# A change to a kernel

A Trainium2 kernel in Tile. Each change is traced through the code before it is run; then its result is given, and at the end why.

## The inputs

From the reference program:

~~~python
D_MODEL = 1024
BATCH = 1
SEQ = 256
DEPTH = 2
CHUNK = 64
N_A_LAYERS = DEPTH // 2
N_B_LAYERS = DEPTH - N_A_LAYERS
N_DENSE_FFN = (DEPTH + 1) // 2
N_MOE_FFN = DEPTH // 2
DEEPNORM_ALPHA = (2.0 * DEPTH) ** 0.25
DEEPNORM_BETA = (8.0 * DEPTH) ** -0.25
LN_EPS = 1e-5
RET_HEADS = 4
RET_QK_DIM = D_MODEL // RET_HEADS
RET_V_WIDTH = 2 * D_MODEL
RET_V_DIM = RET_V_WIDTH // RET_HEADS
RET_IN_WIDTH = 2 * D_MODEL + 2 * RET_V_WIDTH
ROPE_BASE = 10000.0
SB_HEADS = 16
SB_HEAD_DIM = D_MODEL // SB_HEADS
SB_QBLOCK = 128
D_FF = 2816
N_EXPERTS = 8
TOP_K = 2
D_EXPERT = 3584
D_MIX = D_MODEL
ATTN_WIDTH = D_MIX // 2
ATTN_HEAD_DIM = 64
ATTN_HEADS = ATTN_WIDTH // ATTN_HEAD_DIM
DILATED_PATTERNS = ((128, 1), (512, 4), (2048, 16))
ROPE_THETA = 10000.0
MLSTM_WIDTH = D_MIX - ATTN_WIDTH
MLSTM_HEADS = 4
MLSTM_HEAD_DIM = MLSTM_WIDTH // MLSTM_HEADS
MLSTM_CHUNK = 128
MLSTM_CONV = 5
PROJ_COLS = 3 * ATTN_WIDTH + 4 * MLSTM_WIDTH + 4 * MLSTM_HEADS
FFN_CONV = 3
def setup_inputs(seed=0):
    out = dict(first_inputs(seed))
    for name, value in second_inputs(seed + 1).items():
        if name != "x":
            out[name + "_2"] = value
    return out
def setup_inputs(seed=0):
    import zlib
    import numpy as np
    out = dict(_drawn_inputs(seed))
    spreads = {}
    factors = {'mlstm_conv_b_2': 2.986, 'mlstm_head_g_2': 2.669, 'ffn_post_g_2': 3.598}
    for name, (base, spread) in spreads.items():
        noise = np.random.default_rng([zlib.crc32(name.encode()), seed]).standard_normal(out[name].shape)
        drawn = base * np.exp(spread * noise) if base else spread * noise
        out[name] = __import__('jax').numpy.asarray(drawn.astype(out[name].dtype))
    for name, factor in factors.items():
        out[name] = (out[name] * factor).astype(out[name].dtype)
    return out
~~~

## The kernel

This version passes the check below. Parts that the changes do not touch are left out, as marked.

~~~python
import math
from contextlib import ExitStack
import numpy as np
import concourse.bass as bass
import concourse.tile as tile
from concourse import mybir
from concourse._compat import with_exitstack
F32 = mybir.dt.float32
F32R = mybir.dt.float32r
BF = mybir.dt.bfloat16
I32 = mybir.dt.int32
U32 = mybir.dt.uint32
AF = mybir.ActivationFunctionType
OP = mybir.AluOpType
PSUM = bass.MemoryType.PSUM
S, D = 256, 1024
# ... lines 17 to 22 left out
FT = 22
E = 8
SL = 7
UNIT = 2048
class Stream:
    def __init__(self, nc, pool, pairs, raws, units):
        self.nc, self.pool, self.units, self.pairs = nc, pool, units, pairs
        self.free = [(pool, "raw%d" % i, len(units)) for i in range(raws)]
# ... lines 31 to 34 left out
        self.free = slots + self.free
# ... lines 36 to 42 left out
    def load(self):
        s = self.slot()
        if s is None or self.n_load >= len(self.units):
# ... lines 46 to 51 left out
    def split_h(self):
# ... lines 53 to 56 left out
        self.nc.scalar.activation(h, self.rt[i][0], AF.Copy)
# ... lines 58 to 60 left out
    def split_l(self):
# ... lines 62 to 68 left out
        eng.tensor_tensor(l, r, h.bitcast(F32), op=OP.subtract)
# ... lines 70 to 74 left out
    def advance(self):
        while self.split_h():
            self.split_l()
        while self.split_l():
            pass
        while self.load():
            pass
# ... lines 82 to 95 left out
def half(f):
    return slice(f * 512, f * 512 + 512)
class Net:
# ... lines 99 to 107 left out
        self.ps = pool("ps", 1, space=PSUM)
        ctx.enter_context(tc.manual_schedule())
    def prepare(self, units):
        self.W = Stream(self.nc, self.ring, self.PAIRS, self.RAWS, units)
    def psA(self):
        return self.ps.tile([128, 2, 512], F32, tag="A", name="pa", bufs=2)
    def psP(self, shape, dt=F32):
        return self.ps.tile(shape, dt, tag="P", name="pp", bufs=4)
# ... lines 116 to 121 left out
    def consts(self):
# ... lines 123 to 126 left out
        self.slot = self.load(gl, a["c_slot"], [128, 128], "slot")
# ... lines 128 to 135 left out
        nc.gpsimd.tensor_tensor(self.wr[:, :, E:], wr, self.wr[:, :, :E].bitcast(F32), op=OP.subtract)
# ... lines 137 to 150 left out
    def split(self, h, l, src, eng=None):
        self.nc.scalar.activation(h, src, AF.Copy)
        (eng or self.nc.vector).tensor_tensor(l, src, h.bitcast(F32), op=OP.subtract)
# ... lines 154 to 159 left out
    def projA(self):
        h, l = self.get8()
        ps = self.psP([128, 2, S])
# ... lines 163 to 173 left out
    def projB(self):
        w = self.get8()
        ps = self.psP([128, 2, 256])
# ... lines 177 to 180 left out
    def out_unit(self, acc, w, yh, yl, u, t, first, last):
        h, l = (x.rearrange("p (k c) -> p k c", k=2) for x in w)
        s = tok(t)
        for kk in range(2):
            k = 2 * u + kk
            for i, (x, ww) in enumerate(((yh, h), (yh, l), (yl, h))):
                for f in range(2):
                    self.nc.tensor.matmul(acc[:, f, :], lhsT=x[:, k, s], rhs=ww[:, kk, half(f)],
                                          start=(first and kk == 0 and i == 0), stop=(last and kk == 1 and i == 2))
    def proj_out(self, yh, yl, n, joint):
        accs = [self.psA(), self.psA()]
        m = 4
        for u in range(n - m):
            w = self.W.get()
            for t in range(2):
                self.out_unit(accs[t], w, yh, yl, u, t, u == 0, False)
            self.W.done()
            self.W.advance()
        self.tail(accs, [(yh, yl, u) for u in range(n - m, n)], n == m, joint)
    def tail(self, accs, items, first, joint, hooks=()):
        m = len(items)
        ws = [self.W.get() for _ in range(m)]
        for i, (yh, yl, u) in enumerate(items):
            if i < len(hooks):
                hooks[i]()
            self.out_unit(accs[0], ws[i], yh, yl, u, 0, first and i == 0, i == m - 1)
        self.W.advance()
        joint.stats(0, accs[0])
        accs[1] = accs[1] or self.psA()
        for i, (yh, yl, u) in enumerate(items):
            self.out_unit(accs[1], ws[i], yh, yl, u, 1, first and i == 0, i == m - 1)
# ... lines 212 to 214 left out
            if i in (0, m - 2):
                self.W.advance()
        joint.stats(1, accs[1])
        if joint.order[-1] is not None:
            self.W.advance()
    def head(self, joint, n=4):
        ws, ps = [], []
        for i in range(n):
# ... lines 223 to 225 left out
            ps.append(self.psP([128, 2, 256]))
            self.tokB(ps[i], ws[i], 0)
        self.W.pool_of = (0, 1)
# ... lines 229 to 232 left out
    def features(self, first, n, pool):
        nc, last = self.nc, None
        def copied(ps):
            x = pool.tile([128, 2, 256], F32, tag="fl", name="fl", bufs=2)
            nc.scalar.activation(x, ps, AF.Copy)
            return x
        def flip(x):
            pt = self.psP([128, 2, S])
# ... lines 241 to 245 left out
        for ps in first:
            x = copied(ps)
            if last is not None:
# ... lines 249 to 251 left out
        ps = self.projA()
# ... lines 253 to 256 left out
    def rstd(self, var, eps, scale, n=1, tag="rs"):
        sd = self.small(n, tag + "_sd")
        self.nc.scalar.activation(sd, var, AF.Sqrt, bias=eps, scale=scale)
# ... lines 260 to 262 left out
    def start(self):
        nc, a = self.nc, self.a
        self.xh, self.xl = self.new_xT()
        W = self.W
# ... lines 267 to 269 left out
        for p in range(4):
            s = half(p)
            nc.sync.dma_start(xr[:, s], a["xT"][:, s])
            nc.sync.dma_start(t[:, s], W.units[0][:, s])
        for p in range(4):
            s = half(p)
            self.split(fh[:, s], fl[:, s], xr[:, s])
            self.split(h[:, s], l[:, s], t[:, s])
        W.ht[0] = (h, l)
        W.free += [sx, sw]
        W.n_load = W.n_h = W.n_l = 1
        W.advance()
        nc.sync.dma_start(self.new_x(), a["x"])
    def rotary(self, ps, out, cos, sin, scale, pool):
# ... lines 284 to 286 left out
        for t, cs in ((t1, cos), (t2, sin)):
            nc.vector.scalar_tensor_tensor(t, ps, scale, cs[:, None, :].to_broadcast([128, 2, S]),
                                           op0=OP.mult, op1=OP.mult)
        nc.gpsimd.tensor_tensor(out[:, 0, :], t1[:, 0, :], t2[:, 1, :], op=OP.subtract)
        nc.gpsimd.tensor_tensor(out[:, 1, :], t2[:, 0, :], t1[:, 1, :], op=OP.add)
    def retention(self):
        nc, tc, a = self.nc, self.tc, self.a
        W = self.W
        with tc.tile_pool(name="r1", bufs=1) as p, tc.tile_pool(name="r2", bufs=2) as w:
# ... lines 296 to 302 left out
            def scores(h):
                ps = self.psP([128, 384])
# ... lines 305 to 310 left out
                nc.vector.tensor_tensor(sc[:, h, :], ps, dec[:, h, :], op=OP.mult)
            on = {}
            def pv(h, t):
                ps = self.psP([128, 512])
                vs = half(h)
# ... lines 316 to 320 left out
                st = self.sm.tile([128, 6], F32, tag="st1", name="st1")
                nc.vector.bn_stats(st, ps)
                mv = self.small(2, "mv")
                nc.vector.bn_aggr(mv, st)
                r = self.rstd(mv[:, 1:2], self.eps_ln, 1.0)
                on[h, t] = w.tile([128, 512], F32, tag="wk", name="on")
                nc.vector.tensor_scalar(on[h, t], ps, mv[:, 0:1], r, op0=OP.subtract, op1=OP.mult)
            def tr(h, t):
                o = on.pop((h, t))
                ps = self.psP([128, 4, 128])
                for j in range(4):
                    nc.tensor.transpose(ps[:, j, :], o[:, tok(j)], self.ident)
                nc.scalar.activation(onT[:, 4 * h:4 * h + 4, tok(t)], ps, AF.Copy)
            for i in range(2):
                for h in range(RH):
                    ps = self.projA()
                    self.rotary(ps, qk[:, i, h], cs[:, 0, :], cs[:, 1, :], 1.0, w)
                    W.advance()
            nc.scalar.preload_act_table_set("sqrt_and_others")
            todo = []
            for h in range(RH):
                for u in range(2):
                    ps = self.projB()
                    c = h * 512 + u * 256
                    nc.scalar.activation(v[:, :, c:c + 256], ps, AF.Copy)
# ... lines 346 to 355 left out
                    W.advance()
# ... lines 357 to 360 left out
            yh = p.tile([128, 16, S], F32R, tag="b0", name="yh")
            yl = p.tile([128, 16, S], F32R, tag="b1", name="yl")
            for j in range(8):
# ... lines 364 to 369 left out
                sg = w.tile([128, 2, S], F32, tag="wk", name="sg")
                nc.scalar.activation(sg, ps, AF.Silu)
                nc.vector.tensor_tensor(sg, sg, onT[:, 2 * j:2 * j + 2, :], op=OP.mult)
                self.split(yh[:, 2 * j:2 * j + 2, :], yl[:, 2 * j:2 * j + 2, :], sg)
                W.advance()
            self.proj_out(yh, yl, 8, joint)
            return joint
    def ffn(self, joint0):
        nc, tc, W = self.nc, self.tc, self.W
        with tc.tile_pool(name="f1", bufs=1) as p, tc.tile_pool(name="f2", bufs=2) as w:
            joint = LayerNorm(self, p, w, 1)
            yh = p.tile([128, FT, S], F32R, name="yh")
            yl = p.tile([128, FT, S], F32R, name="yl")
            for j, ps in enumerate(self.features(self.head(joint0), FT, w)):
                if j == 0:
                    nc.scalar.preload_act_table_set("silu_and_others")
                sg = w.tile([128, S], F32, tag="sg", name="sg")
                nc.scalar.activation(sg, ps[:, 0, :], AF.Silu)
                nc.vector.tensor_tensor(sg, sg, ps[:, 1, :], op=OP.mult)
                self.split(yh[:, j, :], yl[:, j, :], sg)
                W.advance()
            self.proj_out(yh, yl, FT // 2, joint)
            return joint
    def stick(self, joint0):
        nc, tc, a, W = self.nc, self.tc, self.a, self.W
# ... lines 395 to 412 left out
        def z(c):
            A = self.psA()
# ... lines 415 to 422 left out
            nc.scalar.activation(e, e, AF.Exp, scale=-1.0)
            nc.scalar.activation(e, e, AF.Ln, bias=1.0)
            nc.vector.scalar_tensor_tensor(e, A[:, :, :384], 0.0, e, op0=OP.max, op1=OP.add)
            d = e.rearrange("p j (b t) -> p j b t", b=3)[:, :, 0::2, :]
            nc.gpsimd.tensor_tensor(d, d, mask[:, None, None, :].to_broadcast([128, 2, 2, 128]), op=OP.mult)
# ... lines 428 to 446 left out
        def pv(c):
            x = wt.pop(c)
            ps = self.psP([128, S])
# ... lines 450 to 458 left out
        for u in range(3):
            nc.scalar.activation(v[:, :, u * 256:u * 256 + 256], next(first), AF.Copy)
            W.advance()
        kx = w.tile([128, 2, 384], F32, tag="w", name="kx")[:, :, :256]
        nc.scalar.activation(kx, next(first), AF.Copy)
        nc.scalar.preload_act_table_set("natural_log_exp_and_others")
        for u in range(1, 8):
            W.advance()
            ps = self.projA()
            if u == 1:
                pk = self.psP([128, 2, S])
# ... lines 470 to 472 left out
                nc.scalar.activation(kT[:, :2, :], pk, AF.Copy)
            i = u // 2
            nc.scalar.activation((qT if u % 2 else kT)[:, 2 * i:2 * i + 2, :], ps, AF.Copy,
                                 scale=0.125 if u % 2 else 1.0)
# ... lines 477 to 484 left out
        W.advance()
        wv, ps = self.get8(), self.psP([128, 2, 256])
# ... lines 487 to 492 left out
        nc.scalar.activation(v[:, :, 768:], ps, AF.Copy)
# ... lines 494 to 502 left out
        self.tail([self.psA(), None], [(oh, ol, u) for u in range(4)], True, joint,
                  [lambda: None, lambda: between(7), last])
        return joint
    def open_moe(self):
        W = self.W
        self.mp = p = self.span.enter_context(self.tc.tile_pool(name="m1", bufs=1))
        self.moe_i = i = W.n_get
        end = i + 6 * E * SL
# ... lines 511 to 513 left out
    def moe(self, joint0):
        nc, tc, a, W = self.nc, self.tc, self.a, self.W
        with self.span:
            p, o = self.mp, self.shared
            end = self.moe_i + 6 * E * SL
# ... lines 519 to 537 left out
            def logits(t):
                ps = self.psP([2 * E, 128])
                self.mm3(ps, [(self.wr[:, k, :], x[:, k, tok(t)]) for k in range(KC) for x in (self.xh, self.xl)])
                nc.scalar.activation(lt[:, t, :], ps, AF.Copy)
                ps = self.psP([128, E])
                nc.tensor.matmul(ps, lhsT=lt[:, t, :], rhs=self.fold, start=True, stop=True)
                nc.scalar.activation(lg[:, t, :], ps, AF.Copy)
            def route(t):
# ... lines 546 to 550 left out
                nc.vector.tensor_tensor(sel[:, t, :], s1[:, 0, t, :], s1[:, 1, t, :], op=OP.add)
            logits(0)
            joint0.trans(1)
            for t in range(2):
                nc.scalar.activation(x3h[:, t, :], self.x[:, t, :], AF.Copy)
            nc.gpsimd.tensor_tensor(x3l[:, 0, :], self.x[:, 0, :], x3h[:, 0, :].bitcast(F32), op=OP.subtract)
# ... lines 557 to 561 left out
            nc.vector.tensor_tensor(x3l[:, 1, :], self.x[:, 1, :], x3h[:, 1, :].bitcast(F32), op=OP.subtract)
            route(1)
            ps = self.psP([128, 3, E])
# ... lines 565 to 569 left out
            nc.vector.scalar_tensor_tensor(posm, ps[:, :2, :], 1.0, sel, op0=OP.add, op1=OP.mult)
            nc.vector.tensor_scalar(posm, posm, -1.0, None, op0=OP.add)
            def onehot(dst, e, base):
                for t in range(2):
                    if base:
                        nc.vector.tensor_scalar(dst[:, t], slot, float(base), posm[:, t, e:e + 1],
                                                op0=OP.add, op1=OP.is_equal)
                    else:
                        nc.vector.tensor_scalar(dst[:, t], slot, posm[:, t, e:e + 1], None, op0=OP.is_equal)
            PM, XG = {}, {}
            def onehots(pr):
                PM[pr] = p.tile([128, 2, 2, 128], F32R, tag="PM", name="PM", bufs=2)
                for i in range(2):
                    onehot(PM[pr][:, :, i], 2 * pr + i, 0)
            onehots(0)
            nc.vector.tensor_reduce(mc, ps[:, 2, :], axis=mybir.AxisListType.X, op=OP.max)
            nc.vector.tensor_copy(mci, mc)
            def gather(dh, dl, src, n, kk):
                for x, d, eng in ((x3h, dh, 0), (x3l, dl, 1)):
                    q = self.psP([128, 2, n])
                    for j in range(2):
                        k = 2 * kk + j
                        for t in range(2):
                            nc.tensor.matmul(q[:, j, :], lhsT=x[:, t, tok(k)], rhs=src(t),
                                             start=(t == 0), stop=(t == 1))
                    if eng:
                        nc.vector.tensor_copy(d[:, 2 * kk:2 * kk + 2, :], q)
                    else:
                        nc.scalar.activation(d[:, 2 * kk:2 * kk + 2, :], q, AF.Copy)
            def gather_step(pr, kk):
                if kk == 0:
                    XG[pr] = self.new_xT() if pr % 2 else (
                        o.tile([128, KC, S], F32R, tag="kT", name="xgh"),
                        p.tile([128, KC, S], F32R, tag="xgl", name="xgl"))
                gather(XG[pr][0], XG[pr][1], lambda t: PM[pr][:, t], 256, kk)
            acc = self.x
            nc.vector.tensor_tensor(pw[:, :, 0:1], top[:, :, 1:2], top[:, :, 0:1], op=OP.subtract)
            def gates():
                nc.scalar.preload_act_table_set("exp_and_others")
                nc.scalar.activation(pw[:, :, 0:1], pw[:, :, 0:1], AF.Exp)
                nc.scalar.preload_act_table_set("silu_and_others")
                nc.vector.tensor_scalar(pw[:, :, 1:2], pw[:, :, 0:1], 1.0, None, op0=OP.add)
                nc.vector.reciprocal(pw[:, :, 2:3], pw[:, :, 1:2])
                nc.vector.tensor_tensor(pw[:, :, 3:4], pw[:, :, 0:1], pw[:, :, 2:3], op=OP.mult)
                for t in range(2):
                    nc.vector.tensor_scalar(gate[:, t, :], s1[:, 0, t, :], pw[:, t, 2:3], None, op0=OP.mult)
                    nc.vector.scalar_tensor_tensor(gate[:, t, :], s1[:, 1, t, :], pw[:, t, 3:4], gate[:, t, :],
                                                   op0=OP.mult, op1=OP.add)
                nc.gpsimd.tensor_scalar(acc, acc, ALPHA, None, op0=OP.mult)
            def slot_gate(dst, src, e):
                q = self.psP([128, 1])
                for t in range(2):
                    nc.tensor.matmul(q, lhsT=src[:, t].bitcast(F32), rhs=gate[:, t, e:e + 1],
                                     start=(t == 0), stop=(t == 1))
                nc.scalar.activation(dst, q, AF.Copy)
            def back(dst, src):
                q = self.psP([128, 2, 128])
                for t in range(2):
                    nc.tensor.transpose(q[:, t, :], src[:, t].bitcast(F32), self.ident)
                nc.scalar.activation(dst, q, AF.Copy)
            def mm_in(q, xh, xl, h, l, k0, nk=4):
                h = h.rearrange("p (k c) -> p k c", k=nk)
                l = l.rearrange("p (k c) -> p k c", k=nk)
                for kk in range(nk):
                    k = k0 + kk
                    for i, (x, ww) in enumerate(((xh, h), (xh, l), (xl, h))):
                        nc.tensor.matmul(q, lhsT=x[:, k, :], rhs=ww[:, kk, :], start=(k == 0 and i == 0),
                                         stop=(k == KC - 1 and i == 2))
            def mm_out(A, hh, hl, h, l, s, k0, nk=2):
                h = h.rearrange("p (k c) -> p k c", k=nk)
                l = l.rearrange("p (k c) -> p k c", k=nk)
                for kk in range(nk):
                    k = k0 + kk
                    for i, (x, ww) in enumerate(((hh, h), (hh, l), (hl, h))):
                        for f in range(2):
                            nc.tensor.matmul(A[:, f, :], lhsT=x[:, k, :], rhs=ww[:, kk, half(f)],
                                             start=(s == 0 and k == 0 and i == 0),
                                             stop=(s == SL - 1 and k == 3 and i == 2))
            def act(g, u, y):
                nc.scalar.activation(y, g, AF.Silu)
                nc.vector.tensor_tensor(y, y, u, op=OP.mult)
                return y
            def parts():
                return [p.tile([128, 4, 128], F32R, tag=x, name=x) for x in ("hh", "hl")]
            def turn(y, hh, hl):
                q = self.psP([128, 4, 128])
                for j in range(4):
                    nc.tensor.transpose(q[:, j, :], y[:, tok(j)], self.ident)
                self.split(hh, hl, q)
# ... lines 659 to 677 stand in the diff
                ov_w, ov_x = (x.rearrange("p k s -> p (k s)") for x in self.new_xT())
                ov_h, ov_l = ov_w[:, :D], ov_w[:, D:]
                gh, gl = (ov_x[:, i * D:i * D + D].rearrange("p (k s) -> p k s", k=KC) for i in range(2))
                P2 = p.tile([128, 2, 2, 128], F32R, tag="PM", name="P2", bufs=2)[:, :, 0]
                T2 = p.tile([128, 2, 128], F32R, tag="PT", name="T2")
                hh, hl = parts()
                A = self.psA()
                def unit(ap, i):
                    nc.sync.dma_start(ov_r, ap[:, i * D:i * D + D])
                    self.split(ov_h, ov_l, ov_r)
                    return ov_h, ov_l
                with tc.If(most > 128):
                    for e in range(E):
                        onehot(P2, e, 128)
                        back(T2, P2)
                        sg = sgate[:, E + e:E + e + 1]
                        slot_gate(sg, P2, e)
                        for kk in range(4):
                            gather(gh, gl, lambda t: P2[:, t], 128, kk)
                        for s in range(SL):
                            gu = []
                            for i in range(2):
                                q = self.psP([128, 512])
                                for j in range(4):
                                    mm_in(q, gh, gl, *unit(a["moe_w_in"][e, s, i, j // 2], j % 2), 2 * j, 2)
                                gu.append(q)
                            turn(act(*gu, ov_r[:, :512]), hh, hl)
                            for j in range(4):
# ... lines 706 to 712 stand in the diff
                if st is not None:
                    e, s = st
                    if st == (4, 2):
                        overflow()
                    if st == (0, 0):
                        gather_step(0, 0)
                    xh, xl = (t[:, :, tok(e % 2)] for t in XG[e // 2])
                    g = self.psP([128, 512])
                    for hf in range(2):
                        if st == (0, 0):
                            for kk in range(2 * hf + (hf == 0), 2 * hf + 2):
                                gather_step(0, kk)
                        mm_in(g, xh, xl, *W.get(), 4 * hf)
                        W.done()
                        if hf or st != (0, 0):
                            W.advance()
                if st == (0, 0):
                    gates()
                if prev is not None:
                    hh, hl = parts()
                    turn(prev[2], hh, hl)
                if part is not None and s == 1:
                    combine(*part, 0)
                if st is not None:
                    u = self.psP([128, 512])
                    for hf in range(2):
                        mm_in(u, xh, xl, *W.get(), 4 * hf)
                        W.done()
                        W.advance()
                    y = act(g, u, self.sm.tile([128, 512], F32, tag="z", name="y"))
                    if st == (E - 1, 1):
                        joint = MoeNorm(self, o, p, 3, 0)
                    if part is not None and s == 1:
                        combine(*part, 1)
                        part = None
                    if s == 2:
                        PT[e] = p.tile([128, 2, 128], F32R, tag="PT", name="PT")
                        back(PT[e], PM[e // 2][:, :, e % 2])
                        slot_gate(sgate[:, e:e + 1], PM[e // 2][:, :, e % 2], e)
                    if e % 2 == 1 and e < E - 1:
                        if s == 2:
                            onehots(e // 2 + 1)
                        elif s > 2:
                            gather_step(e // 2 + 1, s - 3)
                if prev is not None:
                    pe, psl, _ = prev
                    if psl == 0:
                        A = self.psA()
# ... lines 761 to 771 stand in the diff
            joint.trans(0)
            W.pool_of = (1, 2)
            combine(*part, 1)
            joint.stats(1, acc[:, 1, :])
            W.advance()
            return joint
    def hybrid(self, l, joint0):
        nc, tc, a, W = self.nc, self.tc, self.a, self.W
        with tc.tile_pool(name="h1", bufs=1) as p, tc.tile_pool(name="h2", bufs=2) as w:
            mix = p.tile([128, 2, 512], F32, name="mix")
            wg = mix.rearrange("p t c -> p (t c)")[:, :KC * 100].rearrange("p (k c) -> p k c", k=KC)
            nc.gpsimd.dma_start(wg, a["w_gate"][l])
            con = self.load(p, a["c_hyb"], [128, 7, 128], "con")
            bias = con[:, :4, :].rearrange("p (t s) c -> p t (s c)", t=2)
            cm, negid = con[:, 4:6, :], con[:, 6, :]
            lay = self.load(p, a["conv5"][l], [128, 49], "lay")
            cw = lay[:, :48].rearrange("p (c k) -> p c k", k=6)
            gbias = lay[:100, 48:49]
            hg = p.tile([128, 512], F32, name="hg")
            nc.gpsimd.dma_start(hg, bcast(a["head_g"][l], 512))
            cs = self.rot2
            gs = p.tile([128, 2, KC, 100], F32R, tag="at", name="gs")
            gh, gl = gs[:, 0], gs[:, 1]
            negm = p.tile([128, 2, 128], BF, name="negm")
            qk = p.tile([128, 2, 4, S], F32, tag="qk", name="qk")
            v = p.tile([128, 2, 512], F32, name="v")
            mqk = p.tile([128, 8, S], F32, tag="mqk", name="mqk")
            va = p.tile([128, 2, 4, 129], F32, tag="va", name="va")
            nc.gpsimd.memset(va[:, :, :, 128:129], 1.0)
            sg = p.tile([128, 2, 512], F32, tag="sg", name="sg")
            ya = [p.tile([128, 4, S], F32R, name=x) for x in ("yh", "yl")]
            M = p.tile([36, S], F32, name="M")
            tmp = p.tile([36, S], F32, name="tmp")
            cols = p.tile([128, 2, 2, 36], F32, name="gcols")
            li, B = (mix[:36, 0, i * S:i * S + S] for i in range(2))
            def prepare():
                self.split(gh, gl, wg)
                nc.scalar.activation(negm, cm, AF.Copy)
            def gating():
                ps = self.psP([100, S])
                self.mm3(ps, [q for k in range(KC) for q in (
                    (gh[:, k, :], self.xh[:, k, :]), (gh[:, k, :], self.xl[:, k, :]),
                    (gl[:, k, :], self.xh[:, k, :]))])
                lf = mix[64:100, 0, :S]
                lt = mix[64:100, 0, S:2 * S]
                nc.scalar.preload_act_table_set("natural_log_exp_and_others")
                nc.vector.tensor_scalar(li, ps[:36, :], gbias[:36], None, op0=OP.add)
                nc.vector.tensor_scalar(lf, ps[64:, :], gbias[64:], None, op0=OP.add)
                nc.vector.scalar_tensor_tensor(lt, lf, -1.0, lf, op0=OP.mult, op1=OP.max)
                nc.scalar.activation(lt, lt, AF.Exp, scale=-1.0)
                nc.scalar.activation(lt, lt, AF.Ln, bias=1.0)
                nc.vector.scalar_tensor_tensor(lf, lf, 0.0, lt, op0=OP.min, op1=OP.subtract)
                nc.gpsimd.memset(B, 0.0)
                nc.gpsimd.memset(M, 0.0)
                def scan(o, x, r, op):
                    nc.vector.tensor_tensor_scan(o[0:4, :], x[r:r + 4, :], x[r:r + 4, :], 0.0,
                                                 op0=op, op1=OP.bypass)
                    y = x[r + 32:r + 36, ::-1]
                    nc.vector.tensor_tensor_scan(o[32:36, ::-1], y, y, 0.0, op0=op, op1=OP.bypass)
                scan(B, mix[:, 0, :S], 64, OP.add)
                nc.vector.tensor_tensor(li, li, B, op=OP.subtract)
                scan(M, mix[:, 0, :S], 0, OP.max)
                nc.vector.tensor_tensor(tmp, B, M, op=OP.add)
                nc.scalar.activation(tmp, tmp, AF.Exp, scale=-1.0)
            def columns():
                ps = self.psP([128, 2, 2, 36])
                for i, src in enumerate((li, tmp)):
                    for t in range(2):
                        nc.tensor.transpose(ps[:, i, t, :], src[:, tok(t)], self.ident[:36, :36])
                nc.vector.tensor_copy(cols, ps)
            at = p.tile([128, 4, 2, S], F32, tag="at", name="at")
            dn = {}
            def rotated(ps):
                x = w.tile([128, 2, 4, 2, 32], F32, tag="cv", name="ro")
                t1, t2 = (w.tile([128, 2, 8, 32], F32, tag="wk", name=n) for n in ("t1", "t2"))
                for t, i in ((t1, 0), (t2, 1)):
                    nc.vector.tensor_tensor(t, ps.rearrange("p t (h d) -> p t h d", d=32),
                                            cs[:, :, i, None, :].to_broadcast([128, 2, 8, 32]), op=OP.mult)
                t1, t2 = (t.rearrange("p t (h i) d -> p t h i d", i=2) for t in (t1, t2))
                nc.vector.tensor_tensor(x[:, :, :, 0, :], t1[:, :, :, 0, :], t2[:, :, :, 1, :], op=OP.subtract)
                nc.vector.tensor_tensor(x[:, :, :, 1, :], t2[:, :, :, 0, :], t1[:, :, :, 1, :], op=OP.add)
                return x.rearrange("p t h i d -> p t (h i d)")
            def flip(dst, x, c=0, scale=1.0):
                ps = self.psP([128, 2, S])
# ... lines 856 to 860 left out
                else:
                    nc.scalar.activation(dst[0], ps, AF.Copy, scale=scale)
            def attend(n):
                A = self.psA()
# ... lines 865 to 875 left out
                if n > 0:
                    nc.scalar.activation(at[:, 2 + (n - 1) % 2], A[:, 0, :].rearrange("p (t s) -> p t s", t=2), AF.Copy)
# ... lines 878 to 881 left out
                for t in range(2):
                    nc.vector.tensor_tensor_reduce(x[:, t, :], ps[:, t, :], bias[:, t, :], 1.0, -3e38, op0=OP.add,
                                                   op1=OP.max, accum_out=m[:, t:t + 1])
                nm = self.small(2, "nm")
                nc.vector.tensor_scalar(nm, m, -1.0, None, op0=OP.mult)
# ... lines 887 to 889 left out
            def normalise(n):
# ... lines 891 to 893 left out
                nc.vector.tensor_tensor(x, x, d[:, :, None].to_broadcast([128, 2, S]), op=OP.mult)
            def pv(c):
                ps = self.psP([128, S])
# ... lines 897 to 903 left out
            def gates(h):
                A = self.psA()
# ... lines 906 to 922 left out
            def mscores(h):
                ps = self.psP([128, 2, S])
# ... lines 925 to 928 left out
                for i, c0, c1, t, s0 in ((0, 0, 256, 0, 0), (0, 256, 384, 1, 128), (1, 0, 128, 0, 0),
                                         (1, 128, 384, 1, 0)):
                    nc.vector.scalar_tensor_tensor(x[:, i, c0:c1], ps[:, t, s0:s0 + c1 - c0], k, x[:, i, c0:c1],
                                                   op0=OP.mult, op1=OP.mult)
            ssq = p.tile([128, 8], F32, name="ssq")
            def mout(h):
                x = Dt.pop(h)
                A = [self.psP([128, 2, 129]) for _ in range(2)]
# ... lines 937 to 954 left out
                for t in range(2):
                    y = mix[:, t, tok(h)]
                    nc.vector.tensor_scalar(y, o(0, t)[:, :128], r[:, 0, t:t + 1], None, op0=OP.mult)
                    nc.vector.scalar_tensor_tensor(y, o(1, t)[:, :128], r[:, 1, t:t + 1], y, op0=OP.mult, op1=OP.add)
                    j = w.tile([128, 128], BF, tag="junk1", name="junk1")
                    nc.scalar.activation(j, y, AF.Square, accum_out=ssq[:, 2 * h + t:2 * h + t + 1])
            def conv(ps, i, u):
                y = w.tile([128, 2, S], F32, tag="cv", name="cv")
                ks = [cw[:, 4 * i + 2 * u + c, :] for c in range(2)]
                for c, k in enumerate(ks):
                    nc.scalar.activation(y[:, c, :], ps[:, c, :], AF.Identity, scale=k[:, 2:3], bias=k[:, 5:6])
                return ps, y, ks, mqk[:, 4 * i + 2 * u:4 * i + 2 * u + 2, :]
            def taps(ps, y, ks, dst):
                for j, (o, s) in ((0, (slice(2, S), slice(0, S - 2))), (1, (slice(1, S), slice(0, S - 1))),
                                  (3, (slice(0, S - 1), slice(1, S))), (4, (slice(0, S - 2), slice(2, S)))):
                    for c, k in enumerate(ks):
                        nc.vector.scalar_tensor_tensor(y[:, c, o], ps[:, c, s], k[:, j:j + 1], y[:, c, o],
                                                       op0=OP.mult, op1=OP.add)
                th = w.tile([128, 2, S], F32, tag="wk", name="th")
                nc.scalar.activation(th, y, AF.Tanh, scale=0.5)
                return dst, th, y
            def silu(dst, th, y):
                nc.vector.scalar_tensor_tensor(dst, th, 1.0, y, op0=OP.add, op1=OP.mult)
# ... lines 978 to 980 left out
            def mnorm():
                nc.scalar.preload_act_table_set("sqrt_and_others")
                nc.scalar.activation(rs, ssq, AF.Sqrt, scale=4.0 / 128, bias=eps4)
                nc.vector.reciprocal(rs, rs)
            def gated(i, ps):
                c = slice(256 * i, 256 * i + 256)
                nc.scalar.activation(sg[:, :, c], ps, AF.Tanh, scale=0.5)
                nc.vector.scalar_tensor_tensor(sg[:, :, c], sg[:, :, c], 1.0,
                                               hg[:, None, c].to_broadcast([128, 2, 256]), op0=OP.add, op1=OP.mult)
            def mfinal(i):
                for h in (2 * i, 2 * i + 1):
                    for t in range(2):
                        y = mix[:, t, tok(h)]
                        nc.vector.scalar_tensor_tensor(y, y, rs[:, 2 * h + t:2 * h + t + 1], sg[:, t, tok(h)],
                                                       op0=OP.mult, op1=OP.mult)
# ... lines 996 to 1001 left out
            for u in range(14):
# ... lines 1003 to 1014 left out
                elif u in (4, 8):
                    i = u // 8
                    nc.scalar.activation(v[:, :, i * 256:i * 256 + 256], ps, AF.Copy)
                elif u in (7, 11):
                    i = u // 11
                    nc.scalar.activation(va[:, :, 2 * i:2 * i + 2, :128], ps.rearrange("p t (h d) -> p t h d", h=2),
                                         AF.Copy)
# ... lines 1022 to 1035 left out
                if u == 3:
                    W.advance()
# ... lines 1038 to 1042 left out
                if u not in (3, 13):
                    W.advance()
# ... lines 1045 to 1050 left out
            self.tail([self.psA(), self.psA()], [(*ya, 0), (*ya, 1), (*ym, 0), (*ym, 1)], True, joint,
                      [lambda: mfinal(1), lambda: normed(0), lambda: normed(1)])
            return joint
    def conv_ffn(self, l, joint0):
        nc, tc, a, W = self.nc, self.tc, self.a, self.W
        with tc.tile_pool(name="c1", bufs=1) as p, tc.tile_pool(name="c2", bufs=2) as w:
            joint = RmsNorm(self, p, w, a["ffn_post_g"][l], a["mix_pre_g"][1] if l == 0 else None)
            cw = self.load(p, a["conv3"][l], [128, 2 * FT, 4], "cw")
            yh = p.tile([128, FT, S], F32R, name="yh")
            yl = p.tile([128, FT, S], F32R, name="yl")
            for j, ps in enumerate(self.features(self.head(joint0), FT, w)):
# ... lines 1062 to 1064 left out
                for c in range(2):
                    k = cw[:, j + c * FT, :]
                    nc.scalar.activation(u[:, c, :], ps[:, c, :], AF.Identity, scale=k[:, 1:2], bias=k[:, 3:4])
                for c in range(2):
                    k = cw[:, j + c * FT, :]
                    nc.vector.scalar_tensor_tensor(u[:, c, 1:], ps[:, c, :S - 1], k[:, 0:1], u[:, c, 1:],
                                                   op0=OP.mult, op1=OP.add)
                    nc.vector.scalar_tensor_tensor(u[:, c, :S - 1], ps[:, c, 1:], k[:, 2:3], u[:, c, :S - 1],
                                                   op0=OP.mult, op1=OP.add)
# ... lines 1074 to 1076 left out
                nc.vector.tensor_tensor(u[:, 0, :], u[:, 0, :], u[:, 1, :], op=OP.mult)
                if more:
                    W.split_l()
                self.split(yh[:, j, :], yl[:, j, :], u[:, 0, :])
                W.advance()
            W.pool_of = (1, 3)
            self.proj_out(yh, yl, FT // 2, joint)
            return joint
class Joint:
# ... lines 1086 to 1093 left out
    def begin(self):
# ... lines 1095 to 1097 left out
        n.W.pool_of, n.W.order = (1, 1), [x for x in self.order if x is not None]
        self.nc.scalar.preload_act_table_set("sqrt_and_others")
        self.src = {}
    def trans(self, t):
# ... lines 1102 to 1105 left out
        for f in range(2):
            q = n.psA()[:, 0, :].rearrange("p (b c) -> p b c", b=4) if t else n.psP([128, 4, 128])
# ... lines 1108 to 1111 left out
    def flat(self, acc):
        return acc if len(acc.shape) == 2 else acc.rearrange("p a b -> p (a b)")
class LayerNorm(Joint):
# ... lines 1115 to 1117 left out
    def norm(self, z, dst, t):
        n, nc = self.n, self.nc
        mv = n.small(2, "mv")
        nc.vector.bn_aggr(mv, self.st)
        r = n.rstd(mv[:, 1:2], n.eps_ln, 1.0)
        for f in range(2):
            s = half(f)
            nc.vector.scalar_tensor_tensor(z[:, s], z[:, s], mv[:, 0:1], self.g[:, s], op0=OP.subtract, op1=OP.mult)
            nc.vector.scalar_tensor_tensor(dst[:, s], z[:, s], r, self.b[:, s], op0=OP.mult, op1=OP.add)
    def stats(self, t, acc):
# ... lines 1128 to 1130 left out
        acc = self.flat(acc)
        z = n.sm.tile([128, D], F32, tag="z", name="z")
        self.st = n.sm.tile([128, 2, 6], F32, tag="st", name="st")
        for f in range(2):
            s = half(f)
            nc.vector.scalar_tensor_tensor(z[:, s], self.xo[:, t, s], ALPHA, acc[:, s], op0=OP.mult, op1=OP.add)
            nc.vector.bn_stats(self.st[:, f, :], z[:, s])
        self.norm(z, self.xn[:, t, :], t)
        self.src[t] = self.xn[:, t, :]
class PreNorm:
    def pre(self, t):
# ... lines 1142 to 1145 left out
        for f in range(2):
            nc.scalar.activation(junk[:, half(f)], x[:, half(f)], AF.Square, accum_out=ss[:, f:f + 1])
        nc.vector.tensor_tensor(ss[:, 2:3], ss[:, 0:1], ss[:, 1:2], op=OP.add)
        r = n.rstd(ss[:, 2:3], n.eps_rms, 1.0 / D)
        z = n.sm.tile([128, D], F32, tag="z", name="z")
        for f in range(2):
            s = half(f)
            nc.vector.scalar_tensor_tensor(z[:, s], x[:, s], r, self.g2[:, s], op0=OP.mult, op1=OP.mult)
        self.src[t] = z
class MoeNorm(LayerNorm, PreNorm):
# ... lines 1156 to 1162 left out
    def stats(self, t, acc):
# ... lines 1164 to 1166 left out
        self.st = n.sm.tile([128, 2, 6], F32, tag="st", name="st")
        for f in range(2):
            nc.vector.bn_stats(self.st[:, f, :], acc[:, half(f)])
        self.norm(acc, self.xn[:, t, :], t)
        self.pre(t)
class RmsNorm(Joint, PreNorm):
    def __init__(self, net, p, w, post, pre, tag="jg"):
        super().__init__(net, p, w)
        if pre is None:
# ... lines 1176 to 1178 left out
    def stats(self, t, acc):
# ... lines 1180 to 1182 left out
        acc = self.flat(acc)
        z = n.sm.tile([128, D], F32, tag="z", name="z")
        ss = n.small(1, "ss")
        nc.scalar.activation(z, acc, AF.Square, accum_out=ss)
        r = n.rstd(ss, n.eps_rms, 1.0 / D)
        for f in range(2):
            s = half(f)
            nc.vector.scalar_tensor_tensor(z[:, s], acc[:, s], r, self.g[:, s], op0=OP.mult, op1=OP.mult)
            nc.vector.tensor_tensor(self.xn[:, t, s], z[:, s], self.xo[:, t, s], op=OP.add)
            if self.g2 is None:
                nc.sync.dma_start(n.a["out"][tok(t), s], self.xn[:, t, s])
        if self.g2 is not None:
            self.pre(t)
    def trans(self, t):
        if self.g2 is not None:
            super().trans(t)
def unit_list(a):
# ... lines 1200 to 1207 left out
    for st in [(e, s) for e in range(E) for s in range(SL)] + [None]:
        if st:
            m += [a["moe_w_in"][st[0], st[1], i, h] for i in range(2) for h in range(2)]
        if prev:
            m += [a["moe_w_out"][prev[0], prev[1], h] for h in range(2)]
        prev = st
# ... lines 1214 to 1266 left out
def layout(i):
    con = np.ascontiguousarray
    def cols(w, order=None):
        n = w.shape[1] // 128
        w = w.reshape(KC, 128, n, 128)
        if order is not None:
# ... lines 1273 to 1289 left out
    w = i["moe_w_in"][0].reshape(E, 2, 4, 128, 2, SL, 512)
    o["moe_w_in"] = con(w.transpose(0, 5, 4, 1, 3, 2, 6)).reshape(E, SL, 2, 2, 128, UNIT)
    w = i["moe_w_out"][0].reshape(E, SL, 2, 2, 128, D)
    o["moe_w_out"] = con(w.transpose(0, 1, 2, 4, 3, 5)).reshape(E, SL, 2, 128, UNIT)
# ... lines 1294 to 1330 left out
~~~

## The check

Each version is built for the chip and then run in the instruction-level simulator with its race detector on. The run must end, and the outputs must be finite and agree with the reference within bounds. A version can fail by a data race, a semaphore race, a deadlock, NaN or inf, wrong values, a read of memory that it has not written, or a refusal by the build. The simulator fills memory that was never written with NaN and refuses most reads of bytes that still belong to an earlier tile. Tile gives a tile its slot at its first write; tiles of one tag take their slots in the order in which the code first writes them, while other ready work may be reordered; a deadlock over slots is found when the kernel is built. The race detector takes semaphore waits and drains, with what follows from them, as order. Queue order serves between TensorE's matmuls and transposes, except in the row-tile case below; on another engine it does not order a compute instruction's write after an earlier compute instruction's read, whatever the distance. It also counts as data races, when nothing orders them, two engines on one PSUM bank and 32-partition quadrant, reads included; two matmuls from different row tiles of one tiling mode into one bank and quadrant; and two Pool instructions in which different Q7 cores both read or both write the same 16 partitions, the cores being counted from each operand's start partition. A wait on an engine's compute instruction covers its earlier compute instructions. Most reads of SBUF or PSUM bytes last written under another tensor's name are refused, padding included.

## Change 1, to the kernel above

~~~diff
--- before.py
+++ after.py
@@ -659,19 +659,22 @@
             def scaled(A, sg):
                 yy = p.tile([128, 2, D], F32R, tag="yy", name="yy")
                 yh, yl = yy[:, 0, :], yy[:, 1, :]
+                q = A.rearrange("p f c -> p (f c)")
+                nc.scalar.activation(yh, q, AF.Copy, scale=sg)
+                nc.vector.scalar_tensor_tensor(yl, q, sg, yh.bitcast(F32), op0=OP.mult, op1=OP.subtract)
+                return yh, yl
+            def combine(P, yh, yl, t, wide=True):
+                q = self.psA() if wide else None
                 for f in range(2):
-                    s = half(f)
-                    nc.scalar.activation(yh[:, s], A[:, f, :], AF.Copy, scale=sg)
-                    nc.vector.scalar_tensor_tensor(yl[:, s], A[:, f, :], sg, yh[:, s].bitcast(F32),
-                                                   op0=OP.mult, op1=OP.subtract)
-                return yh, yl
-            def combine(P, yh, yl, t):
-                for f in range(2):
-                    q = self.psP([128, 512])
+                    r = q[:, f, :] if wide else self.psP([128, 512])
                     for i, y in enumerate((yh, yl)):
-                        nc.tensor.matmul(q, lhsT=P[:, t, :], rhs=y[:, half(f)], start=(i == 0), stop=(i == 1))
-                    o = acc[:, t, half(f)]
-                    nc.vector.tensor_tensor(o, q, o, op=OP.add)
+                        nc.tensor.matmul(r, lhsT=P[:, t, :], rhs=y[:, half(f)], start=(i == 0), stop=(i == 1))
+                    if not wide:
+                        o = acc[:, t, half(f)]
+                        nc.vector.tensor_tensor(o, r, o, op=OP.add)
+                if wide:
+                    o = acc[:, t, :]
+                    nc.vector.tensor_tensor(o, q.rearrange("p f c -> p (f c)"), o, op=OP.add)
             def overflow():
                 most = nc.values_load(mci[0:1, 0:1], min_val=0, max_val=2 * S)
                 ov_r = self.sm.tile([128, D], F32, tag="z", name="ov_r")
@@ -706,7 +709,7 @@
                                 mm_out(A, hh, hl, *unit(a["moe_w_out"][e, s, j // 2], j % 2), s, j, 1)
                         yh, yl = scaled(A, sg)
                         for t in range(2):
-                            combine(T2, yh, yl, t)
+                            combine(T2, yh, yl, t, False)
             prev = part = A = None
             PT = {}
             for st in [(e, s) for e in range(E) for s in range(SL)] + [None]:
@@ -761,11 +764,12 @@
                     for hf in range(2):
                         mm_out(A, hh, hl, *W.get(), psl, 2 * hf)
                         W.done()
-                        if hf == 0 or psl < SL - 1:
+                        if st is not None or hf == 0:
                             W.advance()
                     if psl == SL - 1:
                         part = (PT[pe],) + scaled(A, sgate[:, pe:pe + 1])
-                        W.advance()
+                        if st is None:
+                            W.advance()
                 prev = (e, s, y) if st is not None else None
             combine(*part, 0)
             joint.stats(0, acc[:, 0, :])
~~~

### Trace

1. Hunks in order.
 - `scaled`: two half-width ACT/DVE pairs become one ACT and one DVE instruction over `q`, a [128,1024] view of both banks of `A`. It still writes `yy`.
 - `combine`: new `wide=True`. It takes one `psA()` tile (tag "A", 2 banks, bufs=2), writes each half with `r = q[:, f, :]`, then does one 1024-wide add into `acc[:, t, :]`. With `wide=False` it keeps the two `psP` tiles.
 - `overflow`: its call passes `False`.
 - Loop tail: `W.advance()` after the second `mm_out` half now depends on `st`. The advance after `scaled` runs only when `st is None`.

2. Legality of `scaled`. `A` is [128,2,512] F32, 4096 bytes per partition, two whole banks, so "p f c -> p (f c)" is contiguous. Do ACT and DVE read across two banks? The Trainium skill's page on advanced details says trn2 can read multiple PSUM banks with a single instruction. The kernel also does it elsewhere: `nc.scalar.activation(z, acc, AF.Square, ...)` on a flattened accumulator, and `scalar_tensor_tensor(e, A[:, :, :384], ...)` on DVE. The output `yh` is 1024 F32R in SBUF, and 1024 elements is inside ScalarE's 4K PSUM limit. The DVE op has `q` in PSUM and `yh` in SBUF, so one tensor input from PSUM; `sg` is a [128,1] scalar. The operands are legal.

3. Order in `scaled`. ACT reads banks b, b+1 and writes `yh`; DVE reads the same banks and `yh`. Could ACT and DVE meet on a bank? DVE needs `yh.bitcast(F32)`, all of it written by that one ACT instruction, so Tile's read-after-write wait holds DVE until ACT finishes. The halves used to alternate between banks; now they are strictly serial.

4. `combine` wide, PSUM side. For f=0 the two matmuls have (start, stop) = (1,0), (0,1) in the tile's first bank; f=1 has the same pattern in its second. `start` clears written bits only in the bank it writes, so f=1 does not disturb f=0. Each `r` is [128,512], one bank. Every column of `q` is written before the DVE add, which depends on all four matmuls. PE cannot be writing f=1 while DVE reads f=0, since there is now only one read, after both.

5. `combine`, SBUF side. The add has in0 PSUM [128,1024], and in1 and out both `acc[:, t, :]`, the same addresses element for element. A PSUM source rules out the 2-port modes, and the overlap is exact rather than shifted. `acc` is scaled by GpSimd in `gates()` at (0,0). The first combine is at (1,1), and Tile orders the two through `acc`. Values equal the former ones.

6. Slots of tag "A", by hand. Before the loop `joint0.trans(1)` takes its tiles and is done with them.
 - (0,1): `prev`=(0,0), `A = self.psA()` → A0, say slot 0.
 - (1,0): `psl`=6 finishes A0, and `scaled` reads it.
 - (1,1): `combine(*part, 0)` → C0 in slot 1. After `u`, `combine(*part, 1)` → C1 needs slot 0, released once `scaled`'s DVE read of A0 ends; that read was needed for `yl`, which C0 already consumed. Then `prev`=(1,0) makes A1, which needs slot 1, released by C0's DVE add.
 - (2,1): C0 takes slot 0 after C1's add, C1 takes slot 1 after A1, and A2 takes slot 0.
 
 At most two are live. Does an accumulator ever span a combine? A of expert e+1 is taken after `combine(*part, 1)` in the same trip, and A of expert e is finished in the trip before. So none does in the main loop.

7. Possible engine cycle at (1,1). PE order: g, turn, C0 matmuls, u, C1 matmuls, then A1 matmuls, which wait on DVE's C0 add. DVE has that add queued before `act`'s multiply, which waits for ACT's Silu and u on PE, earlier than A1. The C1 add waits only for PE's C1 matmuls. Nothing ahead of the C0 add on DVE depends on A1. No cycle.

8. Overflow at (4,2). The trip (4,1) left A4 open in one slot. `overflow` takes its own local `A = self.psA()`, first written inside the `If`; the other slot's last holder is a combine tile or `overflow`'s predecessor, already added into `acc`. Would a wide combine here need a third slot? Yes: A4, the overflow accumulator (rewritten each expert) and `q`. The call `combine(T2, yh, yl, t, False)` sets `q = None` and uses `psP`, with the former instructions. After the `If`, C0 at (5,1) is the next tag-"A" tile; A4 has been read by `scaled` at (5,0), and the overflow tile is done.

9. Tail. With `st` None, A7 is finished and `scaled` runs. `combine(*part, 0)` takes one slot, `joint.trans(0)` uses `psP`, and `combine(*part, 1)` takes the slot A7 freed. `joint.stats(0, acc[:, 0, :])` reads only row 0. The next layer's `trans(1)` takes two "A" tiles after the adds. Nothing stays held.

10. The moved `W.advance()`. For hf=0 it always runs, as before. For hf=1 and psl<6, `st` is never None (None comes only with `prev`=(7,6)), so it runs as before. For psl=6 and `st` not None, it now comes before `scaled` instead of after. For `st` None, hf=1 skips it and the later call runs. Each trip has the same number of calls, with the same gets and dones before them. Can the splits, now ahead of `scaled` on ACT and DVE, wait for something behind `scaled`? They wait for a raw load and for pair buffers released by `W.done()`, whose readers are matmuls already issued on PE ahead of any use of `yy`. PE's `mm_out` does not need `scaled`. No cycle. The bodies of `split_h`, `slot` and `open_moe` are partly left out, so which tags feed the stream beyond "raw" is not printed.

11. `yy` (tag "yy", one `tile()` per `scaled`): the previous expert's `yh`, `yl` are last read by combine at s==1, well before the next `scaled`; overflow's use comes after (4,1). Tag "P" loses four tiles per expert from its rotation in the main loop, and none of its users counts on parity.

12. Weighing. The riskiest new access is the combine's tile on the two-slot tag "A", beside an expert accumulator and the overflow accumulator. It closes on `A = self.psA()` coming after `combine(*part, 1)` in the same trip, and on the `False` in `overflow`. No fault was found in the printed lines, and the forecast is that the version passes.

Verdict before the run: it passes the check (chance of passing: 90 in 100).

### Result

The version passed the check.

## Why change 1 passed

A near version deadlocked:

~~~text
DeadlockException: Deadlock detected!
Tile pa_9047 (needed by I-9048, BassTileConditionalBlock from kernel.py::686) is waiting for a slot of tag 'A' of pool 'ps' (bufs=2); only 1 of that tag's slots is held (by pa_8989), but this control-flow block can't start until as many are free as its body uses.
If the tiles on a line above must be live at the same time, raise bufs= for their tag or give some of them another tag.
  line 1325, in kernel: with tile.TileContext(nc) as tc:
~~~

From that version to this one:

~~~diff
--- before.py
+++ after.py
@@ -664,10 +664,16 @@
                 nc.vector.scalar_tensor_tensor(yl, q, sg, yh.bitcast(F32), op0=OP.mult, op1=OP.subtract)
                 return yh, yl
-            def combine(P, yh, yl, t):
-                q = self.psA()
+            def combine(P, yh, yl, t, wide=True):
+                q = self.psA() if wide else None
                 for f in range(2):
+                    r = q[:, f, :] if wide else self.psP([128, 512])
                     for i, y in enumerate((yh, yl)):
-                        nc.tensor.matmul(q[:, f, :], lhsT=P[:, t, :], rhs=y[:, half(f)], start=(i == 0), stop=(i == 1))
-                nc.vector.tensor_tensor(acc[:, t, :], q.rearrange("p f c -> p (f c)"), acc[:, t, :], op=OP.add)
+                        nc.tensor.matmul(r, lhsT=P[:, t, :], rhs=y[:, half(f)], start=(i == 0), stop=(i == 1))
+                    if not wide:
+                        o = acc[:, t, half(f)]
+                        nc.vector.tensor_tensor(o, r, o, op=OP.add)
+                if wide:
+                    o = acc[:, t, :]
+                    nc.vector.tensor_tensor(o, q.rearrange("p f c -> p (f c)"), o, op=OP.add)
             def overflow():
                 most = nc.values_load(mci[0:1, 0:1], min_val=0, max_val=2 * S)
@@ -704,5 +710,5 @@
                         yh, yl = scaled(A, sg)
                         for t in range(2):
-                            combine(T2, yh, yl, t)
+                            combine(T2, yh, yl, t, False)
             prev = part = A = None
             PT = {}
~~~

The tightest place is tag "A", which has `bufs=2`. When `overflow()` runs at `st == (4, 2)`, expert 4's accumulator is open: trip (4,1) took it with `A = self.psA()` and `mm_out` keeps adding to it until `psl` is 6. One slot therefore remains. The `with tc.If(most > 128):` body first writes overflow's own `A` and reuses that one tile for every expert, so the body uses one slot of the tag. `combine(T2, yh, yl, t, False)` makes `q = None` and takes its tiles from `psP`, so no second "A" slot is needed.

The near version lacked that `False`: its combine always did `q = self.psA()`, so the body used two slots. The message says that "only 1 of that tag's slots is held (by pa_8989)", and that the block "can't start until as many are free as its body uses". Two were needed and one was free. `pa_8989` is likely expert 4's accumulator, whose remaining matmuls are written after the block. That block-entry rule comes from the message; the counts come from the code.

In the main loop the wide tile fits, because `combine(*part, 1)` precedes the next `A = self.psA()`. The near version failed at the build, so it was never simulated; the check runs in a simulator, so it does not show how this version behaves on hardware.

The trace in hindsight. The forecast was right. Step 8 decided it: it counted expert 4's accumulator, overflow's accumulator and a wide `q` as three tiles against two slots, and closed on the `False` argument. Step 6's slot walk covers the main loop and holds. Step 8 did not state the block-entry rule, that the block "can't start until as many are free as its body uses"; that rule is in the message. Step 10's claim that stream buffers are freed by `W.done()`, and step 7's that nothing ahead on DVE depends on the next accumulator, rest partly on left-out stream code. The pass settles for the simulator that the moved `W.advance()` makes no cycle and that the flattened two-bank reads are accepted.

To carry over. When a helper moves its tiles to another PSUM tag, count that tag's slots at each call site: a call inside a `tc.If` body needs every slot that the body's first writes take free at entry, beside any accumulator still open across the block.
